# A change to a kernel

A Trainium2 kernel in raw Bass. Each change is traced through the code before it is run; then its result is given, and at the end why.

## The inputs

From the reference program:

~~~python
D_MODEL = 1024
BATCH = 1
SEQ = 1024
DEPTH = 1
GRID_W = 64
CTX_LEN = 256
D_MIX = D_MODEL
F_WIDTH = D_MIX // 4
N_FGROUPS = 4
FGROUP_DIM = F_WIDTH // N_FGROUPS
SSD_WIDTH = D_MIX - F_WIDTH
SSD_HEAD_DIM = 64
SSD_HEADS = SSD_WIDTH // SSD_HEAD_DIM
SSD_GROUPS = 4
HEADS_PER_GROUP = SSD_HEADS // SSD_GROUPS
D_STATE = 128
BC_WIDTH = SSD_GROUPS * D_STATE
CONV_DIM = SSD_WIDTH + 2 * BC_WIDTH
D_CONV = 7
CHUNK = 128
XBC_OFF = F_WIDTH + SSD_WIDTH
IN_WIDTH = XBC_OFF + CONV_DIM + 2 * SSD_HEADS
D_FF = -(-8 * D_MODEL // (3 * 256)) * 256
N_MOD = 6
EPS = 1e-6
DEPTH_2 = 2
N_MIXERS = 2
N_ATTN_LAYERS = (DEPTH_2 + 1) // 2
N_POOL_LAYERS = DEPTH_2 // 2
N_HEADS = 16
QK_NOPE_DIM = 64
QK_ROPE_DIM = 32
V_HEAD_DIM = 64
Q_LORA_RANK = 256
KV_LORA_RANK = 128
ROPE_THETA = 10000.0
Q_BLOCK = 128
POOL_WINDOWS = (2, 4, 8, 16)
N_POOL_GROUPS = 4
POOL_GROUP_DIM = D_MODEL // N_POOL_GROUPS
N_EXPERT_GROUPS = 8
EXPERTS_PER_GROUP = 8
TOP_K_IN_GROUP = 2
D_EXPERT = 256
LN_EPS = 1e-5
def setup_inputs(seed=0):
    out = dict(first_inputs(seed))
    for name, value in second_inputs(seed + 1).items():
        if name != "x":
            out[name + "_2"] = value
    return out
def setup_inputs(seed=0):
    import zlib
    import numpy as np
    out = dict(_drawn_inputs(seed))
    spreads = {}
    factors = {'ctx': 3.363,
     'b_ada': 2.746,
     'conv_b': 6.462,
     'd_skip': 7.714,
     'mla_q_norm_2': 8.0,
     'mla_kv_norm_2': 8.0,
     'pool_b_2': 3.255,
     'moe_b_grp_2': 21.82,
     'moe_b_exp_2': 24.087}
    for name, (base, spread) in spreads.items():
        noise = np.random.default_rng([zlib.crc32(name.encode()), seed]).standard_normal(out[name].shape)
        drawn = base * np.exp(spread * noise) if base else spread * noise
        out[name] = __import__('jax').numpy.asarray(drawn.astype(out[name].dtype))
    for name, factor in factors.items():
        out[name] = (out[name] * factor).astype(out[name].dtype)
    return out
~~~

## The kernel

This version passes the check below. Parts that the changes do not touch are left out, as marked.

~~~python
from contextlib import ExitStack
import numpy as np
import concourse.bass as bass
from concourse import mybir
F32 = mybir.dt.float32
F32R = mybir.dt.float32r
I32 = mybir.dt.int32
U32 = mybir.dt.uint32
BF16 = mybir.dt.bfloat16
ALU = mybir.AluOpType
ACT = mybir.ActivationFunctionType
AX = mybir.AxisListType
ds = bass.ds
P = 128
L = 1024
D = 1024
LC = 256
NT = L // P
NTC = LC // P
KD = D // P
# ... lines 21 to 25 left out
NG = 4
# ... lines 27 to 40 left out
AH = 16
QL, KVL, RD = 256, 128, 32
LAT = QL + KVL + RD
# ... lines 44 to 57 stand in the diff
    t = np.zeros((P, C_W), np.float32)
    i = np.arange(P)
    t[:, C_ID:C_ID + P] = np.eye(P)
# ... lines 61 to 69 left out
    for g in range(2):
        s = slice(64 * g, 64 * g + 64)
        t[s, C_CB + 64 * g:C_CB + 64 * g + 64] = np.cos(a) / 256
# ... lines 73 to 79 stand in the diff
    a = 2 * np.pi * (np.outer(n, n) % L) / L
    return np.stack([np.cos(a), np.sin(a)], 1).astype(np.float32)
def modulation(nc, K, A):
    NTT = NT + NTC
    with ExitStack() as ctx:
        def sb(n, s, d=F32):
            return ctx.enter_context(nc.sbuf_tensor("ada_" + n, s, d))
# ... lines 87 to 93 left out
        w_in = [K.sem(f"ada_w{k}") for k in range(KD)]
# ... lines 95 to 100 left out
        ident = K.cst[:, C_ID:C_ID + P]
# ... lines 102 to 174 left out
def rms_to_feature_major(nc, K, tag, src, norm, jobs, store=None, split=None, ahead=None, sums=None):
# ... lines 176 to 236 left out
            def _(pool):
                if split:
                    for g, (k, t0, t, n, dst, A_, B_) in enumerate(groups):
                        pool.wait_ge(s_full, g + 1)
                        pool.tensor_copy(split[0][:, k, t * P:(t + n) * P], full[g % 4][:, :]).then_inc(s_hi, 1)
# ... lines 242 to 255 left out
    flat = K.XF[:, :, :].rearrange("p a b -> p (a b)")
    K.wz = flat[:, 0:6 * L].rearrange("p (k n) -> p k n", k=KD)
    K.wu = flat[:, 6 * L:8 * L].rearrange("p (k n) -> p k n", k=KD)
    K.late = [flat[:, 10 * L:12 * L], flat[:, 12 * L:14 * L]]
    K.z_in, K.u_in, K.dt_in, K.g_in = (K.sem("pj_" + n) for n in ("z_in", "u_in", "dt_in", "g_in"))
# ... lines 261 to 267 left out
def projections(nc, K, A):
    w_dram = A["w_in"][0].rearrange("(k p) n -> p k n", p=P)
    XF, XFc, HT, HTc, ZT, V = K.XF, K.XFc, K.HT, K.HTc, K.ZT, K.V
    ps = K.ps
# ... lines 272 to 274 left out
    with ExitStack() as ctx:
        def sb(n, s, d=F32):
            return ctx.enter_context(nc.sbuf_tensor("pj_" + n, s, d))
# ... lines 278 to 286 left out
        w_in = [K.sem(f"pj_w{s}") for s in range(2)]
        dt_mm, dt_ok, z_mm, z_ev, u_mm, u_ev, v_mm, v_ev = (K.sem("pj_" + n) for n in ("dtmm", "dtok", "zmm", "zev", "umm", "uev", "vmm", "vev"))
# ... lines 289 to 296 left out
        modT, l_ok, one = sb("modT", [P, 16]), K.sem("pj_lok"), sb("one", [P, P])
        ident = K.cst[:, C_ID:C_ID + P]
# ... lines 299 to 489 left out
def ssd(nc, K, A):
    XF, XFc, TOK, ps, cst = K.XF, K.XFc, K.TOK, K.ps, K.cst
    Y = XF[:, 0:6, :].rearrange("p a b -> p (a b)").rearrange("p (t n) -> p t n", n=SW)
    K.Y = Y
    ident = cst[:, C_ID:C_ID + P]
# ... lines 495 to 504 left out
        def sb(n, s, d=F32):
            return ctx.enter_context(nc.sbuf_tensor("sd_" + n, s, d))
        dt, dA, cs, ecs, W, Eend = (sb(n, [P, NTT, 24]) for n in ("dt", "dA", "cs", "ecs", "W", "Eend"))
        ones = sb("ones", [P, P])
# ... lines 509 to 731 left out
    Y, ZT, V, HT, X, ps = K.Y, K.ZT, K.V, K.HT, K.X, K.ps
    ident = K.cst[:, C_ID:C_ID + P]
# ... lines 734 to 736 left out
        def sb(n, s, d=F32):
            return ctx.enter_context(nc.sbuf_tensor("mo_" + n, s, d))
        dft = sb("dft", [P, 2, 2, L])
# ... lines 740 to 844 left out
            def _(pool):
                for t in range(NT):
                    pool.wait_ge(fin, t + 1)
                    pool.wait_ge(x_in[t % 2], 16 * (t // 2 + 1))
                    pool.tensor_tensor(X[:, t, :], X[:, t, :], xin[:, t % 2, :], ALU.add).then_inc(addd, 1)
def load_gate_up(sp, A, w_raw, w_in, i, s, free=None):
# ... lines 851 to 853 left out
        src = A[name][0].rearrange("(k p) n -> p k n", p=P)
        sp.dma_start(w_raw[j][:, :, :], src[:, :, ds(i * 2 * P + s * P, P)]).then_inc(w_in[j], 16)
def gate_up(nc, K, A, HH, HL, w_raw, w_in, mid, d_raw, d_in):
    ps = K.ps
# ... lines 858 to 860 left out
        def sb(n, s, d=F32):
            return ctx.enter_context(nc.sbuf_tensor("gu_" + n, s, d))
# ... lines 863 to 943 left out
    ps, X = K.ps, K.X
# ... lines 945 to 947 left out
        def sb(n, s, d=F32):
            return ctx.enter_context(nc.sbuf_tensor("dn_" + n, s, d))
# ... lines 950 to 1043 left out
            def _(pool):
                pool.wait_ge(x_in, 16)
                for t in range(NT):
                    pool.wait_ge(fin, t + 1)
                    pool.tensor_tensor(X[:, t, :], X[:, t, :], T[:, t % 2, :], ALU.add).then_inc(scl, 1)
def first_block(nc, K, A, lasting):
    with ExitStack() as ctx, ExitStack() as x_ctx, ExitStack() as h_ctx, ExitStack() as mid_ctx:
        def right(stack, n, s, d=F32):
            return stack.enter_context(nc.sbuf_tensor(n, s, d, side="right"))
        K.x_ss = right(ctx, "x_ss", [P, NT])
        K.G1, K.G2 = right(ctx, "G1", [P, D]), right(ctx, "G2", [P, D])
        xreg = right(x_ctx, "x1", [P, 10 * D])
        K.XC = xreg[:, :].rearrange("p (t n) -> p t n", n=D)
        K.X = K.XC[:, 0:NT, :]
        K.ZT = xreg[:, 0:NT * SW].rearrange("p (t n) -> p t n", n=SW)
        K.V = xreg[:, NT * SW:NT * SW + NT * 512].rearrange("p (t n) -> p t n", n=512)
        hreg = right(h_ctx, "h1", [P, 10 * D])
        K.HT = hreg[:, 0:KD * L].rearrange("p (k t) -> p k t", t=L)
        K.HTc = hreg[:, KD * L:KD * L + KD * LC].rearrange("p (k t) -> p k t", t=LC)
        K.TOK = hreg[:, :].rearrange("p (t n) -> p t n", n=SW + 512)
        K.hraw = hreg[:, :]
# ... lines 1065 to 1090 left out
        K.X = lasting.enter_context(nc.sbuf_tensor("x2", [P, NT, D], F32))[:, :, :]
        down(nc, K, A, mid, d_raw, d_in)
def layer_norm(nc, K, A, tag, i, j, store, transpose=True, combine=False, router=None):
    X, HT, ps = K.X, K.HT, K.ps
    NR = 8 + NE
    with ExitStack() as ctx:
        def sb(n, s, d=F32):
            return ctx.enter_context(nc.sbuf_tensor(tag + n, s, d))
# ... lines 1099 to 1102 left out
        NY = 3
# ... lines 1104 to 1166 left out
            def _(pool):
                pool.wait_ge(gb_in, 32)
                for t in range(NT):
                    pool.wait_ge(normed, t + 1)
                    pool.tensor_tensor(X[:, t, :], X[:, t, :], g[:, :], ALU.mult).then_inc(scaled, 1)
# ... lines 1172 to 1218 left out
def latents(nc, K, A):
    X, HT, ps, cst = K.X, K.HT, K.ps, K.cst
    ident = cst[:, C_ID:C_ID + P]
# ... lines 1222 to 1224 left out
    with ExitStack() as ctx:
        def sb(n, s, d=F32):
            return ctx.enter_context(nc.sbuf_tensor("la_" + n, s, d))
# ... lines 1228 to 1236 left out
        (w_in, p_in, pr, tr0, ev0, mm, ev, sq, var, rt, rc, nm, rope, sins, tr, eva, evv, vmm, ve, one) = (K.sem("la_" + n) for n in (
            "w_in", "p_in", "pr", "tr0", "ev0", "mm", "ev", "sq", "var", "rt", "rc", "nm", "rope", "sins", "tr", "eva", "evv", "vmm", "ve", "one"))
        src = [(lat, 0), (lat, P), (lat, QL), (KR, 0), (T3, 0)]
        with nc.Block() as block:
            @block.sync
            def _(sp):
                sp.dma_start(posi[:, :], A["positions_2"][0].rearrange("(a p) -> a p", p=P)).then_inc(p_in, 16)
                sp.dma_start(w[:, :, :], A["mla_w_in_2"][0].rearrange("(k p) n -> p k n", p=P)).then_inc(w_in, 16)
                sp.dma_start(K.WKV[:, :, :], A["mla_w_ukv_2"][0].rearrange("p (h n) -> p h n", n=P)).then_inc(w_in, 16)
# ... lines 1246 to 1315 left out
            def _(pool):
                pool.memset(T3[:, :, 0:64], SCALE)
                pool.memset(KR[:, :, 0:64], 0.0).then_inc(one, 1)
# ... lines 1319 to 1380 left out
def attention(nc, K, A):
    ps, cst = K.ps, K.cst
    ident = cst[:, C_ID:C_ID + P]
    OT = K.HT
    cT = [2, 4, 6, 8, 9, 10, 11, 12]
    with ExitStack() as ctx:
        def sb(n, s, d=F32):
            return ctx.enter_context(nc.sbuf_tensor("at_" + n, s, d))
# ... lines 1389 to 1397 left out
        w_in = [K.sem(f"at_w{s}") for s in range(2)]
        w_ok = [K.sem(f"at_wok{s}") for s in range(2)]
        item, q_ev, k_ev, mx, ex, tT, tv, ta, pv, ov = (K.sem("at_" + n) for n in ("item", "qev", "kev", "mx", "ex", "tT", "tv", "ta", "pv", "ov"))
# ... lines 1401 to 1571 left out
    O, X, ps = K.HT, K.X, K.ps
# ... lines 1573 to 1597 left out
            def _(act):
                for n in range(2 * NT):
                    t, h = n // 2, n % 2
                    act.wait_ge(tr, n + 1)
                    act.activation(OF[:, 4 * h:4 * h + 4, t * P:(t + 1) * P], ps[n % 4][:, :].rearrange("p (k q) -> p k q", q=P), ACT.Copy).then_inc(ev, 1)
            @block.vector
            def _(dve):
                for n in range(2 * NT):
                    x = X[:, n // 2, (n % 2) * 512:(n % 2) * 512 + 512]
                    dve.wait_ge(mm, n + 1)
                    dve.scalar_tensor_tensor(out=x, in0=x, scalar=ALPHA, in1=ps[4 + n % 4][:, :], op0=ALU.mult, op1=ALU.add).then_inc(done, 1)
def mla(nc, K, A):
    with ExitStack() as ctx:
        def sb(n, s, d=F32):
            return ctx.enter_context(nc.sbuf_tensor("mla_" + n, s, d))
        K.CQ, K.CKV, K.KT, K.CS = sb("CQ", [P, 2, L]), sb("CKV", [P, L]), sb("KT", [P, L]), sb("CS", [P, L])
        K.VV = sb("VV", [P, NT, D])
        K.wo_in = K.sem("mla_wo_in")
        with nc.sbuf_tensor("mla_WKV", [P, AH, P], F32) as K.WKV:
            latents(nc, K, A)
        K.WO = sb("WO", [P, KD, D])
# ... lines 1619 to 1631 stand in the diff
    with ExitStack() as ctx:
        def sb(n, s, d=F32):
            return ctx.enter_context(nc.sbuf_tensor(tag + n, s, d))
        br = sb("br", [P, NR])
        LG = sb("LG", [P, NT, NR])
# ... lines 1637 to 1666 stand in the diff
                    pool.memset(xg, 0.0)
            @block.tensor
            def _(pe):
                pe.wait_ge(a_ok, 1)
                pe.wait_ge(ones_ok, 1)
                pe.matmul(ps[2][:, :], before[:, :], AS[:, :, :], start=True, stop=False)
                for t in range(NT - 1):
# ... lines 1674 to 1681 stand in the diff
            @block.scalar
            def _(act):
                act.wait_ge(sub, 1)
                act.activation(xe[:, :, :], xe[:, :, :], ACT.Exp).then_inc(exd, 1)
                act.wait_ge(sub, 2)
                act.activation(r_[:, 0, :], r_[:, 0, :], ACT.Exp).then_inc(exd, 1)
            @block.vector
# ... lines 1689 to 1695 stand in the diff
                                      br[:, :].unsqueeze(1).to_broadcast([P, 4, NR]), ALU.add)
# ... lines 1697 to 1702 left out
                dve.tensor_tensor(xe[:, :, :], LG[:, :, 0:8], g8[:, :, 0:1].to_broadcast([P, NT, 8]), ALU.subtract).then_inc(sub, 1)
# ... lines 1704 to 1730 left out
                dve.tensor_tensor(AS[:, :, :], Ak[0][:, :, :], Ak[1][:, :, :], ALU.add).then_inc(a_ok, 1)
                dve.wait_ge(exd, 2)
# ... lines 1733 to 1737 left out
                dve.reciprocal(K.GT[:, 0, :], d_[:, 0, :])
# ... lines 1739 to 1770 stand in the diff
                dve.tensor_tensor(sl[:, :, :], sl[:, :, :], ok_[:, :, :], ALU.add)
                dve.drain()
                dve.tensor_copy(sli[:, :, :], sl[:, :, :])
# ... lines 1774 to 1780 left out
                for n in range(2 * NT):
# ... lines 1782 to 1785 left out
                    dve.tensor_scalar(BO[n % 4][:, :], iota(NB), blf[:, k, t:t + 1], cst[:, C_TOK + n:C_TOK + n + 1], ALU.is_equal, ALU.mult).then_inc(oh_ok, 1)
                dve.wait_ge(tmm, 2 * NT)
# ... lines 1788 to 1792 left out
                dve.drain()
# ... lines 1794 to 1808 stand in the diff
    hr = K.hreg
    xg = gather_buffers(K)
    xT = [hr[:, (2 + i) * D:(3 + i) * D].rearrange("p (k r) -> p k r", r=P) for i in range(2)]
    ysb = [hr[:, (4 + i) * D:(5 + i) * D] for i in range(2)]
    sil = [hr[:, 6 * D + i * DE:6 * D + (i + 1) * DE] for i in range(2)]
    hb = [hr[:, 7 * D + i * DE:7 * D + (i + 1) * DE] for i in range(2)]
    hT = [hr[:, 8 * D + i * DE:8 * D + (i + 1) * DE].rearrange("p (k r) -> p k r", r=P) for i in range(2)]
    with ExitStack() as ctx:
# ... lines 1817 to 1819 left out
        ga = [K.sem(tag + f"ga{i}") for i in range(2)]
        sc = [K.sem(tag + f"sc{i}") for i in range(2)]
        (tx, txa, txv, hm, sild, hbd, th, thv, ym, ya, yv, zg, zs) = (K.sem(tag + n) for n in (
            "tx", "txa", "txv", "hm", "sild", "hbd", "th", "thv", "ym", "ya", "yv", "zg", "zs"))
        PEEL = 4
        def wait(eng, sem, b, n, least=0):
# ... lines 1826 to 1835 left out
        with nc.Block() as block:
# ... lines 1837 to 1849 left out
            def _(pool):
# ... lines 1851 to 1864 left out
                def scatter(b, p, half):
# ... lines 1866 to 1872 left out
                    pool.indirect_dma_start(K.yrow, bass.IndirectOffsetOnAxis(ap=ssi[p][:, :], axis=0), ysb[p], None,
                                            bounds_check=2 * L - 1, oob_is_err=False).then_inc(sc[p], 16)
# ... lines 1875 to 1883 left out
                for i in range(2):
                    pool.wait_ge(sc[i], 16 * count // 2)
            @block.tensor
            def _(pe):
                def turn_x(b, p, half):
                    pe.wait_ge(ga[p], half * 16 + 16)
                    wait(pe, txa, b, 0, 1)
                    wait(pe, txv, b, 0, 1)
                    for k in range(KD):
# ... lines 1893 to 1899 stand in the diff
                    for k in range(KD):
                        last = pe.matmul(ps[2 + s % 2][:, :], xT[s % 2][:, k, :], K.W13[s][:, k, :, :], start=k == 0, stop=k == KD - 1)
                    last.then_inc(hm, 1)
                def turn_h(b, p):
                    pe.wait_ge(hbd, b + 1)
                    wait(pe, thv, b, 0, 1)
# ... lines 1906 to 1908 left out
                def second_product(b, s):
# ... lines 1910 to 1930 left out
                def copy_x(b, p):
                    act.wait_ge(tx, b + 1)
                    wait(act, hm, b, -1, 2)
                    act.activation(xT[p][:, 0:4, :].rearrange("p k r -> p (k r)"), ps[0][:, :], ACT.Copy).then_inc(txa, 1)
# ... lines 1935 to 1951 left out
            def _(dve):
                def copy_x(b, p):
                    dve.wait_ge(tx, b + 1)
                    wait(dve, hm, b, -1, 2)
                    dve.tensor_copy(xT[p][:, 4:8, :].rearrange("p k r -> p (k r)"), ps[1][:, :]).then_inc(txv, 1)
                def copy_h(b, p):
                    dve.wait_ge(th, b + 1)
                    wait(dve, ym, b, -1, 2)
                    dve.tensor_copy(hT[p].rearrange("p k r -> p (k r)"), ps[4][:, 0:DE]).then_inc(thv, 1)
# ... lines 1961 to 1966 left out
                def body(b, s, half, quarter):
# ... lines 1968 to 1972 left out
                    wait(dve, th, b, -1, 2)
                    dve.tensor_tensor(hb[s % 2], sil[s % 2], ps[2 + s % 2][:, DE:2 * DE], ALU.mult).then_inc(hbd, 1)
# ... lines 1975 to 1977 left out
                copy_h(count - 1, 1)
                copy_y(count - 1, 1, (count - 1) // 2)
def moe(nc, K, A, layer):
# ... lines 1981 to 1994 stand in the diff
        def sb(n, s, d=F32):
            return ctx.enter_context(nc.sbuf_tensor("pm_" + n, s, d))
# ... lines 1997 to 1999 left out
        bb, sc = sb("bb", [P, D]), sb("sc", [P, D])
        T = sb("T", [P, 2, D])
        w_in, pooled, mm, biased, scaled, done = (K.sem("pm_" + n) for n in ("w_in", "pooled", "mm", "biased", "scaled", "done"))
        with nc.Block() as block:
            @block.sync
            def _(sp):
                for g in range(4):
                    sp.dma_start(w[:, g], A["pool_w_2"][0, g].rearrange("(k p) n -> p k n", p=P)).then_inc(w_in, 16)
                sp.dma_start(bb[:, :], A["pool_b_2"].to_broadcast([P, D])).then_inc(w_in, 16)
                sp.dma_start(sc[:, :], A["pool_scale_2"].to_broadcast([P, D])).then_inc(w_in, 16)
# ... lines 2010 to 2041 left out
            def _(pool):
                pool.wait_ge(w_in, 16 * 6)
                for t in range(NT):
                    pool.wait_ge(biased, t + 1)
                    pool.tensor_tensor(T[:, t % 2, :], T[:, t % 2, :], sc[:, :], ALU.mult).then_inc(scaled, 1)
            @block.tensor
            def _(pe):
                pe.wait_ge(w_in, 16 * 6)
                pe.wait_ge(pooled, 4)
                for t in range(NT):
# ... lines 2052 to 2055 left out
                            last = pe.matmul(ps[2 * (t % 4) + g // 2][:, (g % 2) * 256:(g % 2 + 1) * 256], PM[:, 2 * g + k, t * P:(t + 1) * P],
                                             w[:, g, k, :], start=k == 0, stop=k == 1)
# ... lines 2058 to 2065 stand in the diff
    with ExitStack() as ctx:
# ... lines 2067 to 2073 stand in the diff
        K.clear()
        moe(nc, K, A, 0)
# ... lines 2076 to 2086 left out
    def sem(name, lasting=False):
        s = nc.alloc_semaphore(name=name)
        if not lasting:
            held.append(s)
        return s
# ... lines 2092 to 2096 left out
def build(nc, A):
    with ExitStack() as ctx:
        def sb(n, s, d=F32):
            return ctx.enter_context(nc.sbuf_tensor(n, s, d))
        K = Memory()
        K.sem, K.clear = semaphore_pool(nc)
        K.psum = ctx.enter_context(nc.psum_tensor("psum", [P, 8, 512], F32))
        K.ps = [K.psum[:, i, :] for i in range(8)]
        K.cst = sb("cst", [P, C_W])
        K.cols = sb("cols", [P, NCOL])
        K.A1, K.B1, K.A1c, K.B1c, K.A2, K.B2 = (sb(n, [P, KD]) for n in ("A1", "B1", "A1c", "B1c", "A2", "B2"))
        K.xrow = nc.dram_tensor("xrow", [L, D], F32).ap()
        first_block(nc, K, A, ctx)
        second_block(nc, K, A, ctx)
_INS = ["x", "c", "ctx", "c_ctx", "w_ada", "b_ada", "g_pre_mix", "g_post_mix", "g_pre_ffn", "g_post_ffn", "w_in", "conv_w",
        "conv_b", "dt_bias", "a_log", "d_skip", "g_ssd", "w_out", "w_gate", "w_up", "w_down", "positions_2", "ln_g_2",
# ... lines 2113 to 2125 stand in the diff
    out = nc.dram_tensor("out_0", (1, L, D), F32, kind="ExternalOutput").ap()
# ... lines 2127 to 2130 left out
~~~

## The check

Each version is built for the chip and then run in the instruction-level simulator with its race detector on. The run must end, and the outputs must be finite and agree with the reference within bounds. A version can fail by a data race, a semaphore race, a deadlock, NaN or inf, wrong values, a read of memory that it has not written, or a refusal by the build. The simulator fills memory that was never written with NaN and refuses most reads of bytes that still belong to an earlier tile.

## Change 1, to the kernel above

~~~diff
--- before.py
+++ after.py
@@ -44,14 +44,23 @@
 SCALE = 96.0 ** -0.5
 NE = 64
 DE = 256
-MAIN = NE
-OVER = 16
+GROUPS = 4
+WINDOW_PASSES = (4, 4, 3, 2, 2, 2, 2, 2, 2, 2, 1, 1, 1, 1, 1, 1)
+TURNS = (0, 10, 1, 11, 2, 12, 3, 13, 4, 14, 5, 15, 6, 7, 8, 9)
+FIRST_PASS = [sum(WINDOW_PASSES[v] for v in TURNS[:TURNS.index(w)]) for w in range(len(TURNS))]
+MAIN = sum(WINDOW_PASSES)
+OVER = 64
 NB = MAIN + OVER
+GRANULES, RING = 6, 7
 WINS = (2, 4, 8, 16)
 C_ID, C_UP, C_LO, C_SUP, C_NEG, C_IOTA, C_TOK, C_CB, C_SB, C_FREQ = 0, 128, 256, 384, 512, 640, 768, 784, 912, 1040
 C_POOL = 1056
 C_THR = C_POOL + 16
-C_W = C_THR + 8
+C_TIE = C_THR + 8
+C_TAB = C_TIE + 64
+C_CAP = C_TAB + 64
+C_COL = C_CAP + 64
+C_W = C_COL + 2
 NCOL = 8 + 8 + 8 + 8 + 6 + 2 + 1 + NCV
 COL_GSSD, COL_QN, COL_KVN, COL_CB = 32, 38, 40, 41
 def constant_table():
@@ -73,7 +82,15 @@
         t[s, C_SB + 64 * g:C_SB + 64 * g + 64] = -np.sin(a) / 256
     t[:, C_FREQ:C_FREQ + 16] = (10000.0 ** (-np.arange(0, 32, 2, dtype=np.float32) / np.float32(32))).astype(np.float32)
     t[:, C_POOL:C_POOL + 16] = 1.0 / (np.arange(16) + 1)
-    t[:, C_THR:C_THR + 8] = P * (np.arange(8) + 1)
+    t[:, C_THR:C_THR + 8] = P * np.arange(8)
+    e = np.arange(NE)
+    tie = np.where(e < GROUPS, 2.0 ** 20, 0.0) - e
+    passes = np.array(WINDOW_PASSES)[e // GROUPS]
+    t[:, C_TIE:C_TIE + NE] = tie
+    t[:, C_TAB:C_TAB + NE] = np.array(FIRST_PASS)[e // GROUPS] * P + 32 * (e % GROUPS) + 8192 * (passes - 1)
+    t[:, C_CAP:C_CAP + NE] = 32 * passes
+    t[:NE, C_COL] = tie
+    t[:NE, C_COL + 1] = e
     return t
 def dft_table():
     n = np.arange(L)
@@ -1619,13 +1636,17 @@
         attention(nc, K, A)
         attention_output(nc, K, A)
 def expert_weights(sp, K, A, layer, e, slot, sem):
-    for j, name in enumerate(("moe_w1_2", "moe_w3_2")):
-        src = A[name][layer][ds(e, 1)].rearrange("e (k p) n -> p (e k) n", p=P)
-        sp.dma_start(K.W13[slot][:, :, j, :], src).then_inc(sem, 16)
-    src = A["moe_w2_2"][layer][ds(e, 1)].rearrange("e (k p) n -> p (e k) n", p=P)
-    sp.dma_start(K.W2[slot][:, :, :], src).then_inc(sem, 16)
+    src = A["moe_w"][layer][ds(e, 1)].rearrange("e g p n -> p (e g) n")
+    sp.dma_start(K.WE[slot], src).then_inc(sem, 16)
+def load_granule(sp, K, A, layer, n, experts_of):
+    x, g = n // GRANULES, n % GRANULES
+    for j, e in enumerate(experts_of):
+        src = A["moe_w"][layer][ds(e, 1)][:, g].rearrange("e p n -> p (e n)")
+        sp.dma_start(K.ring[:, n % RING, j, :], src).then_inc(K.g_in[n % RING], 16)
+def ranked(sp, K, w):
+    return [sp.value_load(K.ORD[0:1, GROUPS * w + j:GROUPS * w + j + 1], min_val=0, max_val=NE - 1) for j in range(GROUPS)]
 def gather_buffers(K):
-    return [K.hreg[:, i * D:(i + 1) * D] for i in range(2)]
+    return [K.hreg[:, (4 + i) * D:(5 + i) * D] for i in range(4)]
 def routing(nc, K, A, layer, tag):
     ps, cst = K.ps, K.cst
     NR = 8 + NE
@@ -1637,30 +1658,41 @@
         g8, e8 = sb("g8", [P, NT, 8]), sb("e8", [P, NT, 8])
         gi, ei = sb("gi", [P, NT, 8], U32), sb("ei", [P, NT, 8], U32)
         gs, oh, xe, es = sb("gs", [P, NT]), sb("oh", [P, NT, 8]), sb("xe", [P, NT, 8]), sb("es", [P, NT, 8])
-        big = sb("big", [P, 1024])
+        big = K.hreg[:, 0:1024]
         ek, rk, ok_, sl, ge, r_, d_ = (sb(n, [P, 2, NT]) for n in ("ek", "rk", "ok", "sl", "ge", "r", "d"))
         Ak = [sb(f"A{k}", [P, NT, NE]) for k in range(2)]
         AS = sb("AS", [P, NT, NE], BF16)
-        one64 = sb("one64", [P, NE])
-        cnt, ov, oe, os_ = (sb(n, [P, NE]) for n in ("cnt", "ov", "oe", "os"))
+        one_f = sb("one_f", [NE, P])
+        vrow, G2, R1, TV, TC, DVM, OC = (sb(n, [NE, NE]) for n in ("vrow", "G2", "R1", "TV", "TC", "DVM", "OC"))
+        cc, vcol, rankc, vc, capc, dc, ovc, ovs, oec = (sb(n, [NE, 1]) for n in ("cc", "vcol", "rankc", "vc", "capc", "dc", "ovc", "ovs", "oec"))
+        om = sb("om", [NE, 8])
+        Vrow = sb("Vrow", [P, NE])
+        vi, ri, sbi, cpi, osi, hii = (sb(n, [P, 2, NT], I32) for n in ("vi", "ri", "sbi", "cpi", "osi", "hii"))
+        sbf, cpf, osf, hif = (sb(n, [P, 2, NT]) for n in ("sbf", "cpf", "osf", "hif"))
         one, before = sb("one", [P, P], BF16), sb("before", [P, P], BF16)
         sli, rwi, bli = (sb(n, [P, 2, NT], I32) for n in ("sli", "rwi", "bli"))
         rwf, blf = sb("rwf", [P, 2, NT]), sb("blf", [P, 2, NT])
         RO = [sb(f"RO{i}", [P, P]) for i in range(4)]
         BO = [sb(f"BO{i}", [P, NB]) for i in range(4)]
         vt, v0 = sb("vt", [P, NB]), sb("v0", [P, NB])
-        eo = sb("eo", [P, OVER])
-        w_in, sub, exd, a_ok, rmm, oh_ok, tmm, ones_ok, vi = (K.sem(tag + n) for n in (
-            "w_in", "sub", "exd", "a_ok", "rmm", "oh_ok", "tmm", "ones", "vi"))
+        w_in, sub, exd, a_ok, rmm, oh_ok, tmm, ones_ok = (K.sem(tag + n) for n in (
+            "w_in", "sub", "exd", "a_ok", "rmm", "oh_ok", "tmm", "ones"))
+        rank_ok, order_mm, order_ok, v_ok, v_mm, oe_ok, eo_mm = (K.sem(tag + n) for n in (
+            "rank_ok", "order_mm", "order_ok", "v_ok", "v_mm", "oe_ok", "eo_mm"))
         with nc.Block() as block:
             @block.sync
             def _(sp):
                 sp.dma_start(br[:, 0:8], A["moe_b_grp_2"][layer:layer + 1, :].to_broadcast([P, 8])).then_inc(w_in, 16)
                 sp.dma_start(br[:, 8:NR], A["moe_b_exp_2"][layer:layer + 1, :].to_broadcast([P, NE])).then_inc(w_in, 16)
-                for s in range(4):
-                    expert_weights(sp, K, A, layer, s, s, K.ew_in[s])
+                for n in range(GRANULES):
+                    load_granule(sp, K, A, layer, n, range(GROUPS))
+                sp.wait_ge(order_ok, 1)
+                second = ranked(sp, K, TURNS[1])
+                for n in range(GRANULES, RING):
+                    load_granule(sp, K, A, layer, n, second)
             @block.gpsimd
             def _(pool):
+                pool.memset(one_f[:, :], 1.0)
                 pool.memset(one[:, :], 1.0)
                 pool.tensor_copy(before[:, :], cst[:, C_SUP:C_SUP + P]).then_inc(ones_ok, 1)
                 for xg in gather_buffers(K):
@@ -1674,8 +1706,18 @@
                     pe.matmul(ps[2][:, (t + 1) * NE:NT * NE].rearrange("p (t e) -> p t e", e=NE), one[:, :],
                               AS[:, t:t + 1, :].to_broadcast([P, NT - 1 - t, NE]), start=False, stop=t == NT - 2)
                 for t in range(NT):
-                    last = pe.matmul(ps[3][:, 0:NE], one[:, :], AS[:, t, :], start=t == 0, stop=t == NT - 1)
+                    pe.matmul(ps[3][:, 0:NE], one[:, :], AS[:, t, :], start=t == 0, stop=t == NT - 1)
+                for t in range(NT):
+                    last = pe.matmul(ps[7][0:NE, 0:2], AS[:, t, :], one[:, 0:2], start=t == 0, stop=t == NT - 1)
                 last.then_inc(rmm, 1)
+                pe.wait_ge(rank_ok, 1)
+                pe.matmul(ps[4][0:1, 0:NE], cst[0:NE, C_COL + 1:C_COL + 2], R1[:, :], start=True, stop=True).then_inc(order_mm, 1)
+                pe.wait_ge(v_ok, 1)
+                pe.matmul(ps[1][:, 0:NE], one_f[:, :], DVM[:, :], start=True, stop=True)
+                pe.matmul(ps[0][0:NE, NE:NE + 1], cst[0:NE, C_UP:C_UP + NE], ovc[:, :], start=True, stop=True)
+                pe.matmul(ps[0][0:1, 2 * NE:2 * NE + 1], ovc[:, :], one_f[:, 0:1], start=True, stop=True).then_inc(v_mm, 1)
+                pe.wait_ge(oe_ok, 1)
+                pe.matmul(ps[5][0:1, 0:NE], one_f[:, 0:1], OC[:, :], start=True, stop=True).then_inc(eo_mm, 1)
                 for n in range(2 * NT):
                     pe.wait_ge(oh_ok, n + 1)
                     pe.matmul(ps[6][:, 0:NB], RO[n % 4][:, :], BO[n % 4][:, :], start=n == 0, stop=n == 2 * NT - 1).then_inc(tmm, 1)
@@ -1689,7 +1731,6 @@
             def _(dve):
                 def iota(n):
                     return cst[:, C_IOTA:C_IOTA + n]
-                dve.memset(one64[:, :], 1.0)
                 dve.wait_ge(w_in, 32)
                 for h in range(2):
                     dve.tensor_tensor(LG[:, 4 * h:4 * h + 4, :], ps[4 + h][:, 0:4 * NR].rearrange("p (t n) -> p t n", n=NR),
@@ -1739,32 +1780,77 @@
                 dve.drain()
                 dve.tensor_tensor(K.GT[:, 1, :], K.GT[:, 0, :], r_[:, 0, :], ALU.mult)
                 dve.wait_ge(rmm, 1)
-                dve.tensor_copy(cnt[:, :], ps[3][:, 0:NE])
-                dve.drain()
-                dve.tensor_tensor(big[:, 0:512].rearrange("p (e m) -> p e m", m=8), cnt[:, :].unsqueeze(2).to_broadcast([P, NE, 8]),
-                                  cst[:, C_THR:C_THR + 8].unsqueeze(1).to_broadcast([P, NE, 8]), ALU.is_gt)
-                dve.drain()
-                dve.tensor_reduce(ov[:, :], big[:, 0:512].rearrange("p (e m) -> p e m", m=8), AX.X, ALU.add)
-                dve.drain()
-                dve.tensor_tensor_scan(oe[:, :], one64[:, :], ov[:, :], 0.0, ALU.mult, ALU.add)
-                dve.drain()
-                dve.tensor_tensor(os_[:, :], oe[:, :], ov[:, :], ALU.subtract)
+                dve.scalar_tensor_tensor(out=vrow[:, :], in0=ps[3][0:NE, 0:NE], scalar=float(NE), in1=cst[0:NE, C_TIE:C_TIE + NE], op0=ALU.mult, op1=ALU.add)
+                dve.scalar_tensor_tensor(out=vcol[:, :], in0=ps[7][0:NE, 0:1], scalar=float(NE), in1=cst[0:NE, C_COL:C_COL + 1], op0=ALU.mult, op1=ALU.add)
+                dve.tensor_copy(cc[:, :], ps[7][0:NE, 0:1])
+                dve.drain()
+                dve.tensor_scalar(G2[:, :], vrow[:, :], vcol[:, 0:1], None, ALU.is_gt)
+                dve.drain()
+                dve.tensor_reduce(rankc[:, :], G2[:, :], AX.X, ALU.add)
+                dve.drain()
+                dve.tensor_scalar(R1[:, :], iota(NE)[0:NE], rankc[:, 0:1], None, ALU.is_equal).then_inc(rank_ok, 1)
+                dve.drain()
+                dve.tensor_tensor(TV[:, :], R1[:, :], cst[0:NE, C_TAB:C_TAB + NE], ALU.mult)
+                dve.tensor_tensor(TC[:, :], R1[:, :], cst[0:NE, C_CAP:C_CAP + NE], ALU.mult)
+                dve.drain()
+                dve.tensor_reduce(vc[:, :], TV[:, :], AX.X, ALU.add)
+                dve.tensor_reduce(capc[:, :], TC[:, :], AX.X, ALU.add)
+                dve.drain()
+                dve.tensor_tensor(dc[:, :], cc[:, :], capc[:, :], ALU.subtract)
+                dve.tensor_scalar(DVM[:, :], cst[0:NE, C_ID:C_ID + NE], vc[:, 0:1], None, ALU.mult)
+                dve.drain()
+                dve.tensor_scalar(om[:, :], cst[0:NE, C_THR:C_THR + 8], dc[:, 0:1], None, ALU.is_lt)
+                dve.drain()
+                dve.tensor_reduce(ovc[:, :], om[:, :], AX.X, ALU.add)
+                dve.drain()
+                dve.tensor_single_scalar(ovs[:, :], ovc[:, :], 32768.0, ALU.mult)
+                dve.drain()
+                dve.scalar_tensor_tensor(out=DVM[:, :], in0=cst[0:NE, C_SUP:C_SUP + NE], scalar=ovs[:, 0:1], in1=DVM[:, :], op0=ALU.mult, op1=ALU.add).then_inc(v_ok, 1)
+                dve.wait_ge(order_mm, 1)
+                dve.tensor_copy(K.ORD[:, :], ps[4][0:1, 0:NE]).then_inc(order_ok, 1)
+                b3 = [big[:, k * 512:(k + 1) * 512].rearrange("p (t e) -> p t e", e=NE) for k in range(2)]
                 for k in range(2):
-                    b3 = big[:, 0:512].rearrange("p (t e) -> p t e", e=NE)
-                    dve.tensor_tensor(b3, Ak[k][:, :, :], ps[2][:, :].rearrange("p (t e) -> p t e", e=NE), ALU.mult)
-                    dve.drain()
-                    dve.tensor_reduce(rk[:, k, :], b3, AX.X, ALU.add)
-                    dve.drain()
-                    dve.tensor_tensor(b3, Ak[k][:, :, :], os_[:, :].unsqueeze(1).to_broadcast([P, NT, NE]), ALU.mult)
-                    dve.drain()
-                    dve.tensor_reduce(ok_[:, k, :], b3, AX.X, ALU.add)
-                    dve.drain()
-                dve.tensor_single_scalar(ek[:, :, :], ek[:, :, :], float(P), ALU.mult)
-                dve.tensor_scalar(ok_[:, :, :], ok_[:, :, :], float(P), float((NE - 1) * P), ALU.mult, ALU.add)
-                dve.tensor_single_scalar(ge[:, :, :], rk[:, :, :], float(P), ALU.is_ge)
-                dve.drain()
-                dve.tensor_tensor(ok_[:, :, :], ok_[:, :, :], ek[:, :, :], ALU.subtract)
-                dve.tensor_tensor(sl[:, :, :], rk[:, :, :], ek[:, :, :], ALU.add)
+                    dve.tensor_tensor(b3[k], Ak[k][:, :, :], ps[2][:, :].rearrange("p (t e) -> p t e", e=NE), ALU.mult)
+                dve.drain()
+                for k in range(2):
+                    dve.tensor_reduce(rk[:, k, :], b3[k], AX.X, ALU.add)
+                dve.wait_ge(v_mm, 1)
+                dve.tensor_copy(Vrow[:, :], ps[1][:, 0:NE])
+                dve.tensor_copy(oec[:, :], ps[0][0:NE, NE:NE + 1])
+                dve.tensor_copy(K.EO[:, OVER:OVER + 1], ps[0][0:1, 2 * NE:2 * NE + 1])
+                dve.drain()
+                for k in range(2):
+                    dve.tensor_tensor(b3[k], Ak[k][:, :, :], Vrow[:, :].unsqueeze(1).to_broadcast([P, NT, NE]), ALU.mult)
+                dve.tensor_scalar(OC[:, :], iota(OVER)[0:NE], oec[:, 0:1], None, ALU.is_ge).then_inc(oe_ok, 1)
+                dve.drain()
+                for k in range(2):
+                    dve.tensor_reduce(ok_[:, k, :], b3[k], AX.X, ALU.add)
+                dve.drain()
+                dve.tensor_copy(vi[:, :, :], ok_[:, :, :])
+                dve.tensor_copy(ri[:, :, :], rk[:, :, :])
+                dve.drain()
+                dve.tensor_single_scalar(sbi[:, :, :], vi[:, :, :], 8191, ALU.bitwise_and)
+                dve.tensor_single_scalar(cpi[:, :, :], vi[:, :, :], 13, ALU.arith_shift_right)
+                dve.tensor_single_scalar(osi[:, :, :], vi[:, :, :], 15, ALU.arith_shift_right)
+                dve.tensor_single_scalar(hii[:, :, :], ri[:, :, :], 5, ALU.arith_shift_right)
+                dve.drain()
+                dve.tensor_single_scalar(cpi[:, :, :], cpi[:, :, :], 3, ALU.bitwise_and)
+                dve.tensor_copy(sbf[:, :, :], sbi[:, :, :])
+                dve.tensor_copy(osf[:, :, :], osi[:, :, :])
+                dve.tensor_copy(hif[:, :, :], hii[:, :, :])
+                dve.drain()
+                dve.tensor_copy(cpf[:, :, :], cpi[:, :, :])
+                dve.scalar_tensor_tensor(out=sl[:, :, :], in0=hif[:, :, :], scalar=96.0, in1=sbf[:, :, :], op0=ALU.mult, op1=ALU.add)
+                dve.tensor_scalar(ok_[:, :, :], osf[:, :, :], float(P), float(MAIN * P), ALU.mult, ALU.add)
+                dve.drain()
+                dve.tensor_scalar(cpf[:, :, :], cpf[:, :, :], 32.0, 32.0, ALU.mult, ALU.add)
+                dve.tensor_tensor(sl[:, :, :], sl[:, :, :], rk[:, :, :], ALU.add)
+                dve.tensor_tensor(ok_[:, :, :], ok_[:, :, :], rk[:, :, :], ALU.add)
+                dve.drain()
+                dve.tensor_tensor(ge[:, :, :], rk[:, :, :], cpf[:, :, :], ALU.is_ge)
+                dve.tensor_tensor(ok_[:, :, :], ok_[:, :, :], cpf[:, :, :], ALU.subtract)
+                dve.drain()
+                dve.tensor_tensor(ok_[:, :, :], ok_[:, :, :], sl[:, :, :], ALU.subtract)
                 dve.drain()
                 dve.tensor_tensor(ok_[:, :, :], ok_[:, :, :], ge[:, :, :], ALU.mult)
                 dve.drain()
@@ -1794,15 +1880,202 @@
                 dve.tensor_copy(K.SIDX[:, :], vt[:, :])
                 dve.drain()
                 dve.tensor_single_scalar(K.GIDX[:, :], K.SIDX[:, :], 1, ALU.arith_shift_right)
-                dve.tensor_tensor(big[:, :].rearrange("p (j e) -> p j e", e=NE), iota(OVER).unsqueeze(2).to_broadcast([P, OVER, NE]),
-                                  oe[:, :].unsqueeze(1).to_broadcast([P, OVER, NE]), ALU.is_ge)
-                dve.drain()
-                dve.tensor_reduce(eo[:, :], big[:, :].rearrange("p (j e) -> p j e", e=NE), AX.X, ALU.add)
-                dve.drain()
-                dve.tensor_single_scalar(eo[:, :], eo[:, :], float(NE - 1), ALU.min)
-                dve.drain()
-                dve.tensor_copy(K.EO[:, 0:OVER], eo[:, :])
-                dve.tensor_copy(K.EO[:, OVER:OVER + 1], oe[:, NE - 1:NE])
+                dve.wait_ge(eo_mm, 1)
+                dve.tensor_single_scalar(K.EO[:, 0:OVER], ps[5][0:1, 0:OVER], float(NE - 1), ALU.min)
+def ranked_experts(nc, K, A, layer, tag):
+    ps, cst = K.ps, K.cst
+    ident = cst[:, C_ID:C_ID + P]
+    hr, ring = K.hreg, K.ring
+    NW, NG, NY = len(TURNS), 4, 3
+    passes = [WINDOW_PASSES[w] for w in TURNS]
+    start = [FIRST_PASS[w] for w in TURNS]
+    end = [a + n for a, n in zip(start, passes)]
+    turned = [sum((n + 1) // 2 for n in passes[:x]) for x in range(NW)]
+    window_of = [x for x in range(NW) for _ in range(passes[x])]
+    def bank_pair(q):
+        return (2, 3) if (q - start[window_of[q]]) % 2 else (6, 7)
+    def before(q):
+        same = [r for r in range(q) if bank_pair(r) == bank_pair(q)]
+        return same[-1] if same else None
+    xT = [hr[:, i * D:(i + 1) * D].rearrange("p (k r) -> p k r", r=P) for i in range(4)]
+    xg = gather_buffers(K)
+    hT = [hr[:, 8 * D + i * DE:8 * D + (i + 1) * DE].rearrange("p (k r) -> p k r", r=P) for i in range(4)]
+    with ExitStack() as ctx:
+        def sb(n, s, d=F32):
+            return ctx.enter_context(nc.sbuf_tensor(tag + n, s, d))
+        ysb = [sb(f"y{i}", [P, D]) for i in range(NY)]
+        sil = [sb(f"sil{i}", [P, DE]) for i in range(2)]
+        hb = [sb(f"hb{i}", [P, DE]) for i in range(4)]
+        ga = [K.sem(tag + f"ga{i}") for i in range(NG)]
+        sc = [K.sem(tag + f"sc{i}") for i in range(NY)]
+        (gd, tx, txa, txv, hm, sild, hbd, th, thv, ym, ya, yv) = (K.sem(tag + n) for n in (
+            "gd", "tx", "txa", "txv", "hm", "sild", "hbd", "th", "thv", "ym", "ya", "yv"))
+        with nc.Block() as block:
+            @block.sync
+            def _(sp):
+                for x in range(1, NW):
+                    who = ranked(sp, K, TURNS[x])
+                    for g in range(GRANULES):
+                        n = x * GRANULES + g
+                        if n < RING:
+                            continue
+                        px, pg = (n - RING) // GRANULES, (n - RING) % GRANULES
+                        if pg < 3:
+                            sp.wait_ge(gd, 3 * px + pg + 1)
+                        elif pg == 3:
+                            sp.wait_ge(hm, end[px])
+                        else:
+                            sp.wait_ge(ym, end[px])
+                        load_granule(sp, K, A, layer, n, who)
+            @block.gpsimd
+            def _(pool):
+                def gather(q):
+                    if q >= MAIN:
+                        return
+                    if q >= NG:
+                        pool.wait_ge(tx, 2 * (q - NG) + 2)
+                    pool.indirect_dma_start(xg[q % NG], None, K.xrow, bass.IndirectOffsetOnAxis(ap=K.GIDX[:, q:q + 1], axis=0),
+                                            bounds_check=L - 1, oob_is_err=False).then_inc(ga[q % NG], 16)
+                def scatter(q):
+                    if q >= NY:
+                        pool.wait_ge(sc[q % NY], 16 * (q // NY))
+                    pool.wait_ge(ya, q + 1)
+                    pool.wait_ge(yv, q + 1)
+                    pool.indirect_dma_start(K.yrow, bass.IndirectOffsetOnAxis(ap=K.SIDX[:, q:q + 1], axis=0), ysb[q % NY][:, :], None,
+                                            bounds_check=2 * L - 1, oob_is_err=False).then_inc(sc[q % NY], 16)
+                for q in range(NG + passes[0]):
+                    gather(q)
+                for x in range(NW):
+                    if x + 1 < NW:
+                        for q in range(start[x + 1], end[x + 1]):
+                            gather(q + NG)
+                    for q in range(start[x], end[x]):
+                        scatter(q)
+                for i in range(NY):
+                    pool.wait_ge(sc[i], 16 * len(range(i, MAIN, NY)))
+            @block.tensor
+            def _(pe):
+                def turn_x(x):
+                    for q in range(start[x], end[x]):
+                        pe.wait_ge(ga[q % NG], 16 * (q // NG + 1))
+                        for h, copied in enumerate((txa, txv)):
+                            if q >= 1:
+                                pe.wait_ge(copied, q)
+                            for k in range(4):
+                                last = pe.transpose(ps[4 + h][:, k * P:(k + 1) * P], xg[q % NG][:, (4 * h + k) * P:(4 * h + k + 1) * P], ident)
+                            last.then_inc(tx, 1)
+                def first_product(x):
+                    pe.wait_ge(txa, end[x])
+                    pe.wait_ge(txv, end[x])
+                    for g in range(4):
+                        n = x * GRANULES + g
+                        pe.wait_ge(K.g_in[n % RING], 64 * (n // RING + 1))
+                        for i in range(passes[x]):
+                            if g == 0 and i == 2:
+                                odd = [q for q in range(start[x]) if bank_pair(q) == (2, 3)]
+                                if odd:
+                                    pe.wait_ge(ya, odd[-1] + 1)
+                                    pe.wait_ge(yv, odd[-1] + 1)
+                            for kk in range(2):
+                                k = 2 * g + kk
+                                for j in range(GROUPS):
+                                    r = slice(32 * j, 32 * j + 32)
+                                    last = pe.matmul(ps[i][r, :], xT[i][:, k, r], ring[:, n % RING, j, kk * 512:(kk + 1) * 512],
+                                                     start=k == 0, stop=k == KD - 1)
+                            if g == 3:
+                                last.then_inc(hm, 1)
+                        if g < 3:
+                            last.then_inc(gd, 1)
+                def turn_h(x):
+                    pe.wait_ge(hbd, end[x])
+                    if x + 1 < NW:
+                        pe.wait_ge(txa, end[x + 1])
+                        pe.wait_ge(txv, end[x + 1])
+                    for i in range(passes[x]):
+                        for k in range(2):
+                            at = (i % 2) * DE + k * P
+                            last = pe.transpose(ps[4 + i // 2][:, at:at + P], hb[i][:, k * P:(k + 1) * P], ident)
+                        if i % 2 == 1 or i == passes[x] - 1:
+                            last.then_inc(th, 1)
+                def second_product(x):
+                    slots = [(x * GRANULES + 4 + kk) % RING for kk in range(2)]
+                    for kk in range(2):
+                        pe.wait_ge(K.g_in[slots[kk]], 64 * ((x * GRANULES + 4 + kk) // RING + 1))
+                    for q in range(start[x], end[x]):
+                        i = q - start[x]
+                        pe.wait_ge(thv, turned[x] + i // 2 + 1)
+                        if before(q) is not None:
+                            pe.wait_ge(ya, before(q) + 1)
+                            pe.wait_ge(yv, before(q) + 1)
+                        for h in range(2):
+                            for kk in range(2):
+                                for j in range(GROUPS):
+                                    r = slice(32 * j, 32 * j + 32)
+                                    last = pe.matmul(ps[bank_pair(q)[h]][r, :], hT[i][:, kk, r], ring[:, slots[kk], j, h * 512:(h + 1) * 512],
+                                                     start=kk == 0, stop=kk == 1)
+                        last.then_inc(ym, 1)
+                turn_x(0)
+                for x in range(NW):
+                    first_product(x)
+                    if x + 1 < NW:
+                        turn_x(x + 1)
+                    turn_h(x)
+                    second_product(x)
+            @block.scalar
+            def _(act):
+                def copy_x(x):
+                    for q in range(start[x], end[x]):
+                        i = q - start[x]
+                        act.wait_ge(tx, 2 * q + 1)
+                        act.activation(xT[i][:, 0:4, :].rearrange("p k r -> p (k r)"), ps[4][:, :], ACT.Copy).then_inc(txa, 1)
+                def gates(x):
+                    for q in range(start[x], end[x]):
+                        act.wait_ge(hm, q + 1)
+                        if q >= 2:
+                            act.wait_ge(hbd, q - 1)
+                        act.activation(sil[q % 2][:, :], ps[q - start[x]][:, 0:DE], ACT.Silu).then_inc(sild, 1)
+                def copy_y(x):
+                    for q in range(start[x], end[x]):
+                        act.wait_ge(ym, q + 1)
+                        if q >= NY:
+                            act.wait_ge(sc[q % NY], 16 * (q // NY))
+                        act.activation(ysb[q % NY][:, 0:512], ps[bank_pair(q)[0]][:, :], ACT.Copy).then_inc(ya, 1)
+                copy_x(0)
+                for x in range(NW):
+                    gates(x)
+                    if x + 1 < NW:
+                        copy_x(x + 1)
+                    copy_y(x)
+            @block.vector
+            def _(dve):
+                def copy_x(x):
+                    for q in range(start[x], end[x]):
+                        i = q - start[x]
+                        dve.wait_ge(tx, 2 * q + 2)
+                        dve.tensor_copy(xT[i][:, 4:8, :].rearrange("p k r -> p (k r)"), ps[5][:, :]).then_inc(txv, 1)
+                def gated(x):
+                    for q in range(start[x], end[x]):
+                        i = q - start[x]
+                        dve.wait_ge(sild, q + 1)
+                        dve.tensor_tensor(hb[i][:, :], sil[q % 2][:, :], ps[i][:, DE:2 * DE], ALU.mult).then_inc(hbd, 1)
+                def copy_h(x):
+                    for m in range((passes[x] + 1) // 2):
+                        n = min(2, passes[x] - 2 * m) * DE
+                        dve.wait_ge(th, turned[x] + m + 1)
+                        dve.tensor_copy(hr[:, 8 * D + 2 * m * DE:8 * D + 2 * m * DE + n], ps[4 + m][:, 0:n]).then_inc(thv, 1)
+                def copy_y(x):
+                    for q in range(start[x], end[x]):
+                        dve.wait_ge(ym, q + 1)
+                        if q >= NY:
+                            dve.wait_ge(sc[q % NY], 16 * (q // NY))
+                        dve.tensor_copy(ysb[q % NY][:, 512:1024], ps[bank_pair(q)[1]][:, :]).then_inc(yv, 1)
+                copy_x(0)
+                for x in range(NW):
+                    gated(x)
+                    if x + 1 < NW:
+                        copy_x(x + 1)
+                    copy_h(x)
+                    copy_y(x)
 def experts(nc, K, A, layer, tag, first, count, w_in, w_base):
     ps, cst = K.ps, K.cst
     ident = cst[:, C_ID:C_ID + P]
@@ -1893,7 +2166,7 @@
                         last = pe.transpose(ps[k // 4][:, (k % 4) * P:(k % 4 + 1) * P], xg[p][:, k * P:(k + 1) * P], ident)
                     last.then_inc(tx, 1)
                 def first_product(b, s, quarter):
-                    pe.wait_ge(w_in[s], quarter * 48 + w_base + 48)
+                    pe.wait_ge(w_in[s], quarter * 16 + w_base + 16)
                     pe.wait_ge(txa, b + 1)
                     pe.wait_ge(txv, b + 1)
                     wait(pe, hbd, b, -1, 2)
@@ -1981,14 +2254,18 @@
     with ExitStack() as ctx:
         def sb(n, s, d=F32):
             return ctx.enter_context(nc.sbuf_tensor(f"moe{layer}_" + n, s, d))
-        K.W13 = [sb(f"W13_{s}", [P, KD, 2, DE]) for s in range(4)]
-        K.W2 = [sb(f"W2_{s}", [P, 2, D]) for s in range(4)]
+        K.ring = sb("ring", [P, RING, GROUPS, 1024])
+        K.g_in = [K.sem(f"moe{layer}_g{s}") for s in range(RING)]
         routing(nc, K, A, layer, f"ro{layer}_")
-        experts(nc, K, A, layer, f"ex{layer}_", 0, NE, K.ew_in, K.ew_base)
-        K.ew_base += 48 * NE // 4
+        ranked_experts(nc, K, A, layer, f"ex{layer}_")
+        flat = K.ring[:, :, :, :].rearrange("p r j n -> p (r j n)")
+        raw = [flat[:, s * GRANULES * 1024:(s + 1) * GRANULES * 1024] for s in range(4)]
+        K.WE = [w.rearrange("p (g n) -> p g n", n=1024) for w in raw]
+        K.W13 = [w[:, 0:KD * 2 * DE].rearrange("p (k j n) -> p k j n", k=KD, j=2) for w in raw]
+        K.W2 = [w[:, KD * 2 * DE:].rearrange("p (k n) -> p k n", k=2) for w in raw]
         overflow = nc.values_load(K.EO[0:1, OVER:OVER + 1], min_val=0, max_val=OVER)
         with nc.If(overflow > 0):
-            experts(nc, K, A, layer, f"ov{layer}_", NE, OVER, [K.sem(f"ov{layer}_w{s}") for s in range(4)], 0)
+            experts(nc, K, A, layer, f"ov{layer}_", MAIN, OVER, [K.sem(f"ov{layer}_w{s}") for s in range(4)], 0)
 def pool_mixer(nc, K, A):
     HT, X, ps, cst = K.HT, K.X, K.ps, K.cst
     with ExitStack() as ctx:
@@ -2058,8 +2335,6 @@
                     last.then_inc(mm, 1)
 def second_block(nc, K, A, lasting):
     K.yrow = nc.dram_tensor("yrow", [2 * L, D], F32).ap()
-    K.ew_in = [K.sem(f"ew_in{s}", lasting=True) for s in range(4)]
-    K.ew_base = 0
     K.clear()
     K.hreg = lasting.enter_context(nc.sbuf_tensor("hreg", [P, 9 * D], F32))[:, :]
     K.HT = K.hreg[:, 0:KD * L].rearrange("p (k t) -> p k t", t=L)
@@ -2067,7 +2342,7 @@
         def sb(n, s, d=F32):
             return ctx.enter_context(nc.sbuf_tensor(n, s, d))
         K.GT = sb("GT", [P, 2, NT])
-        K.EO = sb("EO", [P, OVER + 1], I32)
+        K.EO, K.ORD = sb("EO", [1, OVER + 1], I32), sb("ORD", [1, NE], I32)
         K.SIDX, K.GIDX = sb("SIDX", [P, NB], I32), sb("GIDX", [P, NB], I32)
         mla(nc, K, A)
         layer_norm(nc, K, A, "ln0_", 0, 0, K.xrow, router=0)
@@ -2113,13 +2388,19 @@
         "ln_b_2", "mla_w_in_2", "mla_q_norm_2", "mla_w_uq_2", "mla_kv_norm_2", "mla_w_ukv_2", "mla_w_o_2",
         "pool_w_2", "pool_b_2", "pool_scale_2", "moe_w_grp_2", "moe_b_grp_2", "moe_w_exp_2", "moe_b_exp_2",
         "moe_w1_2", "moe_w3_2", "moe_w2_2"]
+_EXPERTS = ("moe_w1_2", "moe_w3_2", "moe_w2_2")
+def packed_experts(w1, w3, w2):
+    n = w1.shape[:2]
+    w13 = np.stack([w.reshape(*n, 4, 2, P, DE) for w in (w1, w3)], 5).transpose(0, 1, 2, 4, 3, 5, 6).reshape(*n, 4, P, 1024)
+    return np.concatenate([w13, w2.reshape(*n, 2, P, D)], 2)
 def kernel(**inputs):
     import concourse.bacc as bacc
     from concourse.bass_utils import run_bass_kernel_spmd
     nc = bacc.Bacc("TRN2", target_bir_lowering=False, num_devices=1)
     arrays, A = {}, {}
-    tables = {"consts": constant_table(), "dft": dft_table()}
-    for name in _INS + list(tables):
+    tables = {"consts": constant_table(), "dft": dft_table(),
+              "moe_w": packed_experts(*(np.asarray(inputs[n]) for n in _EXPERTS))}
+    for name in [n for n in _INS if n not in _EXPERTS] + list(tables):
         a = np.ascontiguousarray(tables[name] if name in tables else inputs[name])
         arrays[f"in_{name}"] = a
         A[name] = nc.dram_tensor(f"in_{name}", a.shape, mybir.dt.from_np(a.dtype), kind="ExternalInput").ap()
~~~

### Trace

1. Hunks in order.
 - Constants: 16 windows, `TURNS`, `FIRST_PASS`, OVER 16→64, new columns TIE, TAB, CAP, COL.
 - `expert_weights` makes one DMA from packed `moe_w`. `load_granule`, `ranked` and four gather buffers at hreg 4D..8D are new.
 - Routing: `big` moves into hreg; ranks, order and V use ps[0], ps[1], ps[3], ps[4], ps[5], ps[7] and seven new semaphores.
 - `ranked_experts` is new: 7-slot ring, banks 0-7, `ga`, `sc`, `gd` and others.
 - `experts` waits 16 per weight load and starts at MAIN.
 - `moe` allocates `ring`, with overflow views over it. `EO` and `ORD` sit on partition 0. The host packs the weights.

2. Constants. The passes sum to 4+4+3+7*2+6*1 = 31, so MAIN=31 and NB=95, within the 128 iota columns and one bank. The base in TAB is at most 29*128+96 = 3808, below 8192; passes-1 is at most 3 (bits 13-14), and the overflow start sits from bit 15. With a start of at most 64, V stays near 2.1M, below 2^24, so fp32 is exact.

3. Is the rank unique? `vrow` and `vcol` are count*64 + tie, with tie = -e, plus 2^20 for e<4. All differ, and experts 0..3 take ranks 0..3, matching the preload `range(GROUPS)`. `R1` is one-hot over rank. The ps[4] product with the column e gives the expert by rank, and `order_ok` precedes SP's `ranked`. Each bracket holds.

4. Slot arithmetic. sl = base + 96*(rk>>5) + rk, so rk=37 gives base+133: next pass, row 5 of its strip. Overflow: MAIN*128 + 128*os + rk - cap, selected by `ge`. Thresholds 0,128,.. below dc count ceil(dc/128). `C_UP` gives inclusive ends; the `C_SUP` term in `DVM` gives exclusive starts. `OC` counts ends <= j, which names block j's expert. Drains stand between dependent Vector operations, including before `big` is overwritten.

5. Routing producers. `one_f` is set before `ones_ok` on the same Pool queue, and each core keeps its own partitions in order. The ps[0], ps[1], ps[4] and ps[5] products wait on `rank_ok`, `v_ok` or `oe_ok`, all after Vector has read the logits out of ps[4] and ps[5]. Vector then waits `order_mm`, `v_mm` or `eo_mm`. `big` occupies hreg 0..1024 and the Pool memset 4096..8192: disjoint.

6. Ring. A granule brings four DMAs, 64 increments; n=0..6 are loaded in routing, n=6 with the second window's experts. n=7 (slot 0) waits gd>=1, after window 0's granule 0 was consumed. n=10 waits hm>=4 and n=11 ym>=4. The last, n=95, reuses 88 = window 14, granule 4, and waits ym>=end[14]. PE waits 64*(n//7+1). No increment of a later fill can reach an earlier wait.

7. Gathers and deadlock. Initially q=0..7 are issued, with q=4 waiting tx>=2. `turn_x(1)` needs q=4,5: present. Pool then gathers q=8 before scatter 0; it waits tx>=10, given by `turn_x(1)`, which comes before `second_product(0)` on PE. In general `turn_x(x+1)` needs q < end[x+1] <= end[x]+4, issued one iteration earlier. Scatter q waits sc 16*(q//3), and both `copy_y` halves wait the same count before refilling. q=30 waits 160: ten earlier scatters of slot 0. It progresses.

8. Banks. `first_product` uses ps[0..3]. `turn_h` waits hbd>=end[x], so the next products into ps[0] and ps[1] follow the gate reads. Pass i==2 waits on the last user of (2,3). `before(q)` guards both output pairs. ps[4] and ps[5] go from x copies to h copies behind `txa`, `txv` and `thv`. Column tiles at 0/32/64/96 write separate quadrants, and the Trainium skill's PSUM page makes the start flag's clearing per bank and quadrant, so the four groups do not clear each other.

9. Reused SBUF. xT is refilled after hm>=end[x]; Vector gets there through `sild`. `hb` is rewritten after `th`, hT after `ym`, `sil` after hbd>=q-1. hT ends at 8D+4*256 = 9D, the end of hreg.

10. Packing. Granule g holds k=2g+kk at kk*512, W1 then W3, 256 each. The product reads exactly that; Silu takes 0:256 and the multiply 256:512. Granules 4 and 5 are W2's two k halves. The overflow views use four slots of 6144 floats, 24576 of the ring's 28672.

11. Space. Ring 114688, hreg 36864, X 32768 and cst 5096 make 189416 bytes. `SIDX`+`GIDX` 760, `EO`+`ORD` 516, `GT` 64 and the six A/B tensors 192 bring 190948. Expert buffers add 12288+2048+4096 = 18432, giving 209380; routing's locals come near 18.7 KB, giving about 209.6 KB. The limit is about 208 KiB. `cols` depends on the unseen NCV; about 3.3 KB remains for it, and nothing printed exceeds that.

12. Overflow path. Is `experts` consistent with the moved gather buffers? It has `xg = gather_buffers(K)`, now starting at 4D and 5D, and still `ysb = [hr[:, (4 + i) * D:(5 + i) * D] ...]`. These are the same bytes. A gather of block 2 into xg[0] and `copy_y` of block 0 into ysb[0] collide; the printed waits order gathers and turns by x, not by y. This path is faulty if entered.

13. Is it entered? `nc.If(overflow > 0)` needs an expert above its capacity: 128 for experts 0..3 and ranks 4..7, 96 for ranks 8..11, 64 for 12..39, 32 for the rest. The mean load is 2048/64 = 32. The router bias draws are scaled by 21.8 and 24.1, but their base size is not printed, so the counts cannot be formed. The descending capacities look fitted to a skewed load with margin. The branch is possible, not certain.

14. Weighing. The main path closes everywhere traced. Its riskiest new access is the shared use of ps[2] and ps[3], closed by the `odd[-1]` wait, `before(q)` and the `hbd` wait in `turn_h`. The one fault is the xg/ysb overlap, live only on overflow, where a data race would show first. The forecast is a pass, with doubt resting on the expert loads.

Verdict before the run: it passes the check (chance of passing: 67 in 100).

### Result

The version failed with a data race.

~~~text
RaceCondition: Single-core race (core 0)
WRITE(hreg) without proper synchronization with prior op WRITE(hreg) that updates ov1_ga0 to 48, but this WRITE only waited on ov1_ga0 >= 32 since its last clear or decrement (28 increments before that are not counted). The prior op is SDMA packets on SWDGE queue 0 (qPoolDynamic) engines 0,1,2,3,4,5,6,7,8,9,10,11,12,13,14,15 (#128 on engine 0).
Prior Instruction I-22252 :  PL DMACopy out=[dt.float32@hreg_set+4096:[[9216, 128], [1, 1024]]] in=[dt.float32@xrow_set:[[1024, 1024], [1, 1024]], dt.int32@ov1_gi0_set:[[1, 128], [1, 1]], R[Pool_val_1023_22250]] queue=qPoolDynamic mode=Copy oob_is_err=False cce_op=AluOpType.bypass single_packet=False ant_dge_precooked=False  update:S[ov1_ga0]+=16
Current Instruction I-23090 : DVE TensorCopy wait:S[ov1_ym]>=1 out=[dt.float32@hreg_set+4608:[[9216, 128], [1, 512]]] in=[dt.float32@psum_set+3072:[[4096, 128], [1, 512]]]  update:S[ov1_yv]++1
~~~

## Trying a fix

Step 12 found it. Pool's gather at hreg+4096 (ov1_ga0 to 48) and Vector's `copy_y` write at hreg+4608 (ov1_ym>=1, bank 6) are xg[0] and the second half of ysb[0]. `ysb` needs bytes of its own: 0 to 2D, vacated by the moved gather buffers.

~~~diff
--- before.py
+++ after.py
@@ -2083,5 +2083,5 @@
     xg = gather_buffers(K)
     xT = [hr[:, (2 + i) * D:(3 + i) * D].rearrange("p (k r) -> p k r", r=P) for i in range(2)]
-    ysb = [hr[:, (4 + i) * D:(5 + i) * D] for i in range(2)]
+    ysb = [hr[:, i * D:(i + 1) * D] for i in range(2)]
     sil = [hr[:, 6 * D + i * DE:6 * D + (i + 1) * DE] for i in range(2)]
     hb = [hr[:, 7 * D + i * DE:7 * D + (i + 1) * DE] for i in range(2)]
~~~

The overflow path then holds ysb at 0..2D, xT at 2D..4D, xg at 4D..6D, and sil, hb and hT above, all disjoint. No byte or semaphore is added, and xg keeps its initialised bytes. `ranked_experts` used 0..2D for xT, but its block has ended by then. The run enters overflow, so a second fault in its weight counts, its packed views or the left-out loop lines could still surface; the printed arithmetic for them closes. Chance of passing: 86 in 100.

The patched version gave wrong values.

~~~text
output 0 (1, 1024, 1024): relative error 2.695e-02 (under 2e-2 is asked for); farthest at (0, 451, 928): -0.6078697443008423 for -1.3099077939987183
~~~

### A second try, on top of the first

The first fault is gone: the run ends, no race is reported, and a wrong value now shows. Granules 0 to 5 are loaded before the ranks exist, with `range(GROUPS)`, so strip j of the first window holds expert j. `tie` lifts experts 0 to 3 by the same 2^20, so their mutual order follows `count*64`. If expert 2 has more tokens than expert 0, it takes the lower rank; `C_TAB` then sends the tokens of at least one of experts 0 to 3 to a strip holding another expert's weights. ORD[0..3] is never read by `ranked`, so nothing corrects this. Step 3 fixed only the set, not the order. A repair can make rank j expert j. Stepping the lift in `tie` does so in both `C_TIE` and `C_COL`, and keeps the early loads.

~~~diff
--- before.py
+++ after.py
@@ -85,5 +85,5 @@
     t[:, C_THR:C_THR + 8] = P * np.arange(8)
     e = np.arange(NE)
-    tie = np.where(e < GROUPS, 2.0 ** 20, 0.0) - e
+    tie = np.where(e < GROUPS, 2.0 ** 20 * (GROUPS - e), 0.0) - e
     passes = np.array(WINDOW_PASSES)[e // GROUPS]
     t[:, C_TIE:C_TIE + NE] = tie
~~~

The lifts are 4, 3, 2 and 1 times 2^20. Each gap exceeds the largest 64*1024 = 65536 from a count, so ranks 0 to 3 are experts 0 to 3 in order. The largest value, about 4.26M, stays below 2^24 and exact. The other 60 ranks and all capacities are unchanged. A further value fault in the newly correct overflow path remains possible, but its slot, block and weight arithmetic agrees in the printed lines. Chance of passing: 90 in 100.

The patched version passed the check.

The patched version passes. The second run no longer reports the race, and the third brings the values within bounds, so each edit has a run behind it; neither was run on a chip. Both faults are cured: `ysb` has bytes of its own, and experts 0 to 3 keep their strips. No wait is added, and the early loads, the ring and the overflow path all stay.

## Why change 1 failed

Two rules decide the case. Buffers live at once may not share bytes: before the change `gather_buffers` gave 0 and D, apart from `ysb` at 4D and 5D, and no wait was needed between them. A chip would be harmed (not run): the Trainium skill's DMA page makes the completion semaphore the ordering an author has, and the Vector copy does not wait for this gather. Whichever write lands last can destroy x rows or y results that are still to be read, and ordering the two writes alone would not protect what the first one wrote until it is read.

Weights loaded before the ranking must sit where the ranking will send their tokens. Before the change slots were numbered by the expert's own index, so a load in index order needed no ranking. A wait alone cannot mend this one. The semaphores are right and the loaded weights belong to another expert, so only the values show it.

The trace in hindsight. Step 12 found the overlap and the two kinds of operation, but it named the wrong gather. By `half * 16 + 16`, an `ov1_ga0` of 48 is the gather of block 4, and the copy of block 0 had already waited for 32, which covers the gather of block 2. Steps 13 and 14 then discounted it: "The descending capacities look fitted to a skewed load with margin" had no printed support. The printed code offers overflow as a supported path under `nc.If(overflow > 0)`, with OVER raised to 64, and the moe biases are scaled by 21.82 and 24.087. A broken path of that kind should have outweighed a guess about loads; the first run entered it.

Step 3 is false where it says "experts 0..3 take ranks 0..3, matching the preload". They take those ranks as a set, in the order of their counts. The race stopped the first run before any value was compared; the second run showed the wrong values, and stepping the lift in `tie` alone brought them within bounds. Step 14's "The main path closes everywhere traced" and "The one fault is the xg/ysb overlap" are therefore false too.

Step 7 miscounts: `TURNS[1]` is window 10, which has one pass, so `turn_x(1)` needs only q=4; its progress argument still stands.

To carry over. When a shared buffer helper is moved for a new routine, recompute its byte ranges against every buffer of each remaining caller, conditional ones included. Where weights are preloaded under a fixed order, check that the ranking fixes the order inside the group, not just the group.
